# A change to a kernel

A Trainium2 kernel in raw Bass. Each change is traced through the code before it is run; then its result is given, and at the end why.

## The inputs

From the reference program:

~~~python
D_MODEL = 1024
BATCH = 1
SEQ = 256
DEPTH = 2
CHUNK = 64
N_MIXERS = 4
Q_BLOCK = 128
EPS = 1e-6
GMLP_CHUNK = 128
GMLP_WIDTH = 1024
GMLP_GROUPS = 8
GMLP_GROUP_DIM = GMLP_WIDTH // GMLP_GROUPS
DIFF_HEADS = 8
DIFF_HEAD_DIM = 64
DIFF_V_DIM = 2 * DIFF_HEAD_DIM
FOX_HEADS = 16
FOX_HEAD_DIM = 64
RNN_WIDTH = 1280
RNN_BLOCKS = 16
RNN_BLOCK_DIM = RNN_WIDTH // RNN_BLOCKS
RNN_CONV = 4
RGLRU_C = 8.0
D_FF = 2816
FFN_CONV = 3
REL_BUCKETS = 32
REL_MAX_DIST = 128
N_A = (DEPTH - 0 + N_MIXERS - 1) // N_MIXERS
N_B = (DEPTH - 1 + N_MIXERS - 1) // N_MIXERS
N_C = (DEPTH - 2 + N_MIXERS - 1) // N_MIXERS
N_D = (DEPTH - 3 + N_MIXERS - 1) // N_MIXERS
DEPTH_2 = 1
D_MIX = D_MODEL
MLA_HEADS = 8
MLA_NOPE = 64
MLA_ROPE = 32
MLA_V = 64
MLA_Q_RANK = 384
MLA_KV_RANK = 256
ROPE_BASE = 10000.0
MOBA_HEADS = 8
MOBA_HEAD_DIM = 64
MOBA_BLOCK = 256
MOBA_TOPK = 3
FFN_RES = 0.5
NEG_INF = -1e30
D_IN = sum(IN_SPLITS)
D_CAT = MLA_HEADS * MLA_V + MOBA_HEADS * MOBA_HEAD_DIM
def setup_inputs(seed=0):
    out = dict(first_inputs(seed))
    for name, value in second_inputs(seed + 1).items():
        if name != "x":
            out[name + "_2"] = value
    return out
def setup_inputs(seed=0):
    import zlib
    import numpy as np
    out = dict(_drawn_inputs(seed))
    spreads = {}
    factors = {'ffn_conv_b': 4.255,
     'ffn1_norm_2': 8.0,
     'mix_norm_2': 8.0,
     'mla_q_norm_2': 8.0,
     'mla_kv_norm_2': 8.0,
     'ffn2_norm_2': 23.134,
     'final_norm_2': 7.412}
    for name, (base, spread) in spreads.items():
        noise = np.random.default_rng([zlib.crc32(name.encode()), seed]).standard_normal(out[name].shape)
        drawn = base * np.exp(spread * noise) if base else spread * noise
        out[name] = __import__('jax').numpy.asarray(drawn.astype(out[name].dtype))
    for name, factor in factors.items():
        out[name] = (out[name] * factor).astype(out[name].dtype)
    return out
~~~

## The kernel

This version passes the check below. Parts that the changes do not touch are left out, as marked.

~~~python
import math
from contextlib import ExitStack
import concourse.bass as bass
from concourse import mybir
F32 = mybir.dt.float32
F32R = mybir.dt.float32r
I32 = mybir.dt.int32
ALU = mybir.AluOpType
ACT = mybir.ActivationFunctionType
AX_X = mybir.AxisListType.X
P = 128
T = 256
TT = T // P
D = 1024
KT = D // P
FF = 2816
NF = FF // P
W = 1024
RAWS = 5
RING = 8
EPS = 1e-6
NEG = -1.0e30
HEADS = 8
# ... lines 24 to 27 left out
SC = P + T
LAMBDA_INIT = 0.8 - 0.6 * math.exp(-0.3 * 1)
REL = 384
GMLP = 0
FFN0 = GMLP + 3 * KT
DIFF = FFN0 + 3 * NF
FFN1 = DIFF + 4 * KT
FFN2 = FFN1 + 3 * NF
MIX = FFN2 + 3 * NF
FFN3 = MIX + 32
PANELS = FFN3 + 3 * NF
# ... lines 39 to 45 stand in the diff
C_QN = C_LNB + KT
C_KVN = C_QN + Q_RANK // P
C_SUB = C_KVN + KV_RANK // P
C_CONV = C_SUB + 1
N_PAR = C_CONV + 2 * NF * 8
K_ID, K_PERM, K_MASK, K_INV = 0, P, 2 * P, 2 * P + SC
# ... lines 52 to 62 left out
def build_program(nc, io):
    with ExitStack() as ctx:
# ... lines 65 to 68 left out
        def sem(name):
            return ctx.enter_context(nc.semaphore(name))
        raw = sb("raw", [P, RAWS, W])
        WH = sb("w_high", [P, RING, W], F32R)
        WL = sb("w_low", [P, RING, W], F32R)
        h = sb("h", [P, TT, D])
        X2 = sb("x_parts", [P, KT, 2, T], F32R)
        AH = sb("a_high", [P, KT, T], F32R)
        AL = sb("a_low", [P, KT, T], F32R)
# ... lines 78 to 113 left out
        subg = sb("subg", [P, 1])
# ... lines 115 to 117 left out
        Y = ps("Y", [P, 4, 512])
        G = ps("G", [P, 4, 512])
        Z, PB = G[:, 2, :], G[:, 3, :]
        ident = cst[:, K_ID:K_ID + P]
# ... lines 122 to 135 left out
        otok = big2[:].rearrange("p (t e d) -> p t e d", t=TT, e=HEADS)
# ... lines 137 to 146 left out
        CH = [AH[:, k, :] for k in range(4)] + [c4h[:]]
        CL = [AL[:, k, :] for k in range(4)] + [c4l[:]]
        def tok(t):
            return slice(t * P, (t + 1) * P)
        def half(c):
            return slice(c * 512, (c + 1) * 512)
        def x_rows(level, t, i):
            k0, n = PARTS[i]
            return X2[:, k0:k0 + n, level, tok(t)]
        def turned(t, i):
            bank = (Y[:, 0, :], Y[:, 1, :], G[:, 2, :], Y[:, 2, :], Y[:, 3, :], Y[:, 0, :])[3 * t + i]
            n = PARTS[i][1]
# ... lines 159 to 165 stand in the diff
        g0_in, gn_in, gp_in = sem("gain_first_in"), sem("gain_pre_in"), sem("gain_post_in")
        par_in, cst_in, ws_in, rel_in, pos_in, lam_in, out_sem = (
            sem(n) for n in ("par_in", "cst_in", "ws_in", "rel_in", "pos_in", "lam_in", "out_stored"))
        consts = sem("consts_set")
        x0h, x0l, rs0_r, d0_r, r0_ps, r0_r = (
            sem(n) for n in ("x0_high", "x0_low", "rs0_r", "diag0_r", "spread0", "spread0_r"))
        rs7_r = sem("rs7_r")
        fx_ps, fx_r, fx_T = sem("first_two_ps"), sem("first_two_r"), sem("first_two_turned")
        ws_masked, rowsum_r, off_r = sem("ws_masked"), sem("rowsum_r"), sem("off_r")
        relt_ps, relt_r, rel_wr, rel_rd, bias_r = (
            sem(n) for n in ("relt_ps", "relt_r", "rel_written", "rel_read", "bias_r"))
        pos_r, ang_r, sin_r, tab_r, dist_r = (sem(n) for n in ("pos_r", "ang_r", "sin_r", "tables_r", "dist_r"))
        lam_s, lam_e = sem("lam_sums"), sem("lam_exp")
        y_done, y_sq, yg_r, yb_r, y_std, h_r = (
            sem(n) for n in ("y_done", "y_squares", "y_gained", "yb_r", "y_std", "h_r"))
        h_sq0, h_sq1, bt_r, h_std, xn_r, xt_r, xh_r, xl_r, hg_r, out0_r, out1_r = (
            sem(n) for n in ("h_squares0", "h_squares1", "bt_r", "h_std", "xn_r", "x_turned", "xh_r", "xl_r", "h_gained",
                          "out0_r", "out1_r"))
        lw_r, sum_r, tap2, taps, ac_r, pr, hh, hl = (
            sem(n) for n in ("lows_r", "summed", "tap2", "taps_r", "gated", "product", "hid_high", "hid_low"))
        v_ps, vg_r, mv_s, lnsd_r, vhat_r, u_sc, u_r, m_r, vp_r, s_r = (
            sem(n) for n in ("v_first", "vg_r", "mean_var", "lnsd_r", "vhat_r", "u_scaled", "u_r", "mixed_r", "vp_r", "s_r"))
        ah, al = sem("a_high_r"), sem("a_low_r")
        v_r, qk_r, sc_r, nm_r, ex_r, at_r, T_r, pt_r, pv_r, ov_r, ss_r, ot_r = (
            sem(n) for n in ("v_r", "qk_r", "scores_r", "negmax_r", "exp_r", "attn_r", "turned", "turned_r",
                             "pv_r", "ov_r", "ss_r", "out_turned"))
        ssd_r, on_r = sem("ssd_r"), sem("on_r")
        cu_r, csq_r, cms, cstd, cdiag, cbc, ch_r, cl_r, kr_ps, kr_r = (
            sem(n) for n in ("cu_r", "csq_r", "cms", "cstd", "cdiag", "cbc", "ch_r", "cl_r", "kr_ps", "kr_r"))
        kt_rot, cb_r, qu_ps, qt_r, mk_r, mlav_r = (sem(n) for n in ("kt_rot", "cb_r", "qu_ps", "qt_r", "mk_r", "mlav_r"))
        ku_ps = sem("ku_ps")
        dv, pc, ac = sem("vector_chain"), sem("pool_chain"), sem("scalar_chain")
        scratch = nc.dram_tensor("rel_rows", [HEADS, 16 * REL], F32)
# ... lines 199 to 207 left out
        Q_DONE = [(qu_ps, 1), (qu_ps, 2), (qu_ps, 3), (used, MIX + 21)]
        K_DONE = [(ku_ps, 1), (used, MIX + 22), (ku_ps, 2), (used, MIX + 23)]
        def seen_turns(a, m):
# ... lines 211 to 222 stand in the diff
            return y_done, 3 * (b - 1) + 2 * t + c + 1
        def sixth(b, t, i):
            return 6 * (b - 1) + 3 * t + i + 1
# ... lines 226 to 228 left out
            return 2 * (b - 1) + t + 1
        @block.sync
        def _(sp):
# ... lines 232 to 238 stand in the diff
                    sp.wait_ge(xn_r, 6 * (b - 1))
                sp.dma_start(gN[:], io["gains"][G_PRE + b:G_PRE + b + 1, :].to_broadcast([P, D])).then_inc(gn_in, 16)
                if b in POST:
                    if b > 1:
                        sp.wait_ge(h_r, 4 * (b - 1))
                    sp.dma_start(gP[:], io["gains"][G_POST + b - 1:G_POST + b, :].to_broadcast([P, D]))\
                        .then_inc(gp_in, 16)
            def x_part(q):
                sp.dma_start(xT[:, 2 * q:2 * q + 2, :], io["xT"][:, 2 * q:2 * q + 2, :]).then_inc(xt_in[q], 16)
# ... lines 248 to 253 left out
            sp.dma_start(relw, io["rel"]).then_inc(rel_in, 16)
            load(5), load(6)
            for t in range(TT):
                sp.dma_start(h[:, t, :], io["x"][t]).then_inc(x_in[t], 16)
            sp.dma_start(cst[:], io["consts"]).then_inc(cst_in, 16)
            load(7)
            sp.dma_start(wsT, io["w_s"]).then_inc(ws_in, 16)
            sp.dma_start(par[:], io["params"]).then_inc(par_in, 16)
            load(8)
            sp.dma_start(bsrow, io["b_s"].to_broadcast([P, D])).then_inc(ws_in, 16)
            load(9)
            sp.dma_start(posi[:, 0:T], io["pos_row"].to_broadcast([P, T])).then_inc(pos_in, 16)
            sp.dma_start(posi[:, T:T + TT], io["pos_col"]).then_inc(pos_in, 16)
            def table_rows(a):
                src = bass.AP(scratch, P - 1 - 16 * a, [[REL - 1, 16], [16 * REL, HEADS], [1, T]])
                sp.dma_start(bias[16 * a:16 * a + 16, :, P:SC], src).then_inc(rel_rd, 16)
            for n in range(10, PANELS):
                for b in range(1, 8):
                    if n == STARTS[b - 1] + 20:
                        gains(b)
                if n == FFN0 + 2:
                    sp.wait_ge(vp_r, 2)
                    sp.wait_ge(rel_wr, 16)
                    sp.dma_start(lamrow[:].rearrange("p a b -> p (a b)"),
# ... lines 278 to 281 left out
            for t in range(TT):
                for c in range(2):
                    sp.wait_ge((out0_r, out1_r)[c], t + 1)
                    sp.dma_start(io["out"][tok(t), half(c)], xn[:, t, half(c)]).then_inc(out_sem, 16)
            sp.wait_ge(out_sem, 64)
        @block.gpsimd
# ... lines 288 to 298 stand in the diff
            pool.wait_ge(relt_r, 1)
            pool.dma_start(scratch_ap.rearrange("e (r c) -> e r c", c=REL),
                           relt[:].unsqueeze(1).to_broadcast([HEADS, 16, REL])).then_inc(rel_wr, 16)
            pool.wait_ge(ws_in, 32)
            g.memset(wsT.rearrange("p (g t) -> p g t", g=KT)[64:128, :, 0:64], 0.0).then_inc(ws_masked, 1)
# ... lines 304 to 310 left out
            link(g.tensor_scalar(turn, turn, 1.5 * 2 ** 23, None, ALU.subtract))
            rest = 2 * math.pi
            for bits in (6, 15, 24, None):
                part = rest if bits is None else math.floor(rest * 2.0 ** bits) / 2.0 ** bits
                rest -= part
                link(g.tensor_scalar(tmp, turn, part, None, ALU.mult))
                link(g.tensor_tensor(ang, ang, tmp, ALU.subtract))
            g.tensor_scalar(ang, ang, 3.1415925, -3.1415925, ALU.min, ALU.max).then_inc(ang_r, 1)
            for q, c0, n in ((0, 0, P), (1, P, T)):
                d = dist[:, c0:c0 + n]
                up, low = posf[:, 1, :], posf[:, 2, :]
                link(g.tensor_scalar(d, up[:, 0:n], up[:, T + q:T + q + 1], 4096.0, ALU.subtract, ALU.mult))
                link(g.tensor_scalar(tmp[:, 0:n], low[:, 0:n], low[:, T + q:T + q + 1], None, ALU.subtract))
                link(g.tensor_tensor(d, d, tmp[:, 0:n], ALU.add))
                link(g.tensor_scalar(tmp[:, 0:n], d, 0.0, 2.0, ALU.max, ALU.mult))
                link(g.tensor_tensor(d, tmp[:, 0:n], d, ALU.subtract))
            g.tensor_tensor(dist[:], dist[:], cst[:, K_MASK:K_MASK + SC], ALU.subtract).then_inc(dist_r, 1)
            pool.wait_ge(sin_r, 1)
            link(g.tensor_tensor(cosk[:], cosk[:], cosk[:], ALU.mult))
            link(g.tensor_scalar(cosk[:], cosk[:], -2.0, 1.0, ALU.mult, ALU.add))
# ... lines 331 to 346 stand in the diff
            made = [0]
            def upto(last):
                for n in range(made[0], min(last, PANELS - 1) + 1):
                    if n >= RING:
                        act.wait_ge(used, n - RING + 1)
                    act.wait_ge(ld[n % RAWS], 16 * (n // RAWS) + 16)
                    s.copy(WH[:, n % RING, :], raw[:, n % RAWS, :]).then_inc(hi, 1)
                    made[0] = n + 1
            loads = [-1]
            def preload(func):
                loads[0] += 1
                s.activation(junk[:, loads[0]:loads[0] + 1], eps[:], func)
            def y_square(b, t, c):
                act.wait_ge(*y_there(b, t, c))
                s.activation(sqj[:, t, half(c)], Y[:, 2 * t + c, :], ACT.Square,
# ... lines 362 to 367 left out
            def h_rms(b, t):
                for c, done in ((0, h_sq0), (1, h_sq1)):
                    if b:
                        act.wait_ge(h_r, quarter(b, t, c))
                    elif c == 0:
# ... lines 373 to 377 left out
                s.activation(sd2[:, t:t + 1], ss2[:, t, 1:2], ACT.Sqrt, bias=bt[:, t:t + 1], scale=1.0 / D)\
                    .then_inc(h_std, 1)
            def x_high(b, t, i):
                act.wait_ge(xt_r, sixth(b, t, i))
                s.copy(x_rows(0, t, i), turned(t, i)).then_inc(xh_r, 1)
            def boundary(b, func):
                base = STARTS[b]
                if b in POST:
                    y_square(b, 0, 0), y_square(b, 0, 1)
# ... lines 387 to 393 stand in the diff
                x_high(b, 0, 2)
                if b in POST:
                    y_square(b, 1, 1)
                    y_root(b, 1)
                h_rms(b, 1)
                preload(func)
                x_high(b, 1, 0), x_high(b, 1, 1), x_high(b, 1, 2)
            def final_norm():
                for t in range(TT):
# ... lines 403 to 405 left out
                    s.activation(xn[:, t, half(0)], xn[:, t, half(0)], ACT.Copy, scale=rs2[:, t:t + 1])\
                        .then_inc(out0_r, 1)
            def first_two(ph, base):
                for t in range(TT):
# ... lines 410 to 413 left out
                    s.copy(first2[:, t, :], G[:, t, :]).then_inc(fx_r, 1)
# ... lines 415 to 422 left out
            def hidden_high(ph, f):
                act.wait_ge(pr, ph * NF + f + 1)
                s.copy(AH[:, f % KT, :], wc[:, f % 2, 1, 0:T]).then_inc(hh, 1)
# ... lines 426 to 434 left out
            def conv_ffn(ph, base):
                def last_tap(f):
                    if f >= 2:
                        act.wait_ge(sum_r, ph * (NF - 2) + f - 1)
                        src = wa[:, f % 2, 0, 0:T], wa[:, f % 2, 1, 0:T]
                    else:
                        act.wait_ge(fx_T, ph + 1)
                        src = turned_two(f, 0), turned_two(f, 1)
# ... lines 443 to 481 left out
            def exps(a):
                b = a % 2
                act.wait_ge(nm_r, a + 1)
                if a >= 2:
                    act.wait_ge(at_r, a - 1)
                for m in range(2):
                    s.activation(wb[:, b, m, 0:P], wa[:, b, m, 0:P], ACT.Exp, bias=nm[:, b, m:m + 1],
                                 accum_out=sm[:, b, m:m + 1])
                    last = s.activation(wb[:, b, m, P:SC], wa[:, b, m, P:SC], ACT.Exp, bias=nm[:, b, 2 + m:3 + m],
                                        accum_out=sm[:, b, 2 + m:3 + m])
                last.then_inc(ex_r, 1)
            def turned_out(a, m):
                act.wait_ge(T_r, seen_turns(a, m) + 1)
                s.copy(wc[:, a % 2, 1 if a < HEADS else m, :], PB[:, 0:SC]).then_inc(pt_r, 1)
            act.dma_start(g0[:], io["gain_first"]).then_inc(g0_in, 16)
            act.wait_ge(consts, 1)
            def x0_high(q):
                act.wait_ge(xt_in[q], 16)
                for k in (2 * q, 2 * q + 1):
                    s.activation(X2[:, k, 0, :], xT[:, k, :], ACT.Copy, scale=g0[:, k:k + 1]).then_inc(x0h, 1)
# ... lines 502 to 518 left out
            for t in range(TT):
                if t == 1:
                    upto(12)
                    act.wait_ge(used, KT)
# ... lines 523 to 528 left out
            s.activation(lnsd[:], lnmv[:, :, 1], ACT.Sqrt, bias=eps[:]).then_inc(lnsd_r, 1)
# ... lines 530 to 535 left out
            def high_s(k):
                act.wait_ge(s_r, k + 1)
                s.copy(AH[:, k, :], sg[:, k, :]).then_inc(ah, 1)
# ... lines 539 to 552 left out
            s.activation(sink[:], posf[:, 0, 0:T], ACT.Sin)
            s.activation(cosk[:], posf[:, 0, 0:T], ACT.Sin, scale=0.5).then_inc(sin_r, 1)
            preload(ACT.Sqrt)
# ... lines 556 to 566 stand in the diff
                if t == 1:
                    upto(DIFF + 12)
                    act.wait_ge(used, DIFF + 8)
                for c in range(2):
                    s.copy(vg[:, t, half(c)], G[:, 2 * t + c, :]).then_inc(v_r, 1)
            def squares_out(e):
                act.wait_ge(ov_r, e + 1)
                for t in range(TT):
                    last = s.activation(rot[:, t * P:(t + 1) * P], otok[:, t, e, :], ACT.Square,
# ... lines 576 to 616 stand in the diff
            ffn(2, FFN2, False)
            B = MIX
            boundary(5, ACT.Sqrt)
            upto(B + 6)
            act.wait_ge(used, B + 4)
            for t in range(TT):
                s.copy(mobaV[:, t, :], G[:, t, :]).then_inc(v_r, 1)
# ... lines 624 to 629 left out
            for k in range(5):
                col = (C_QN + k) if k < 3 else (C_KVN + k - 3)
                s.activation(CH[k], craw[:, k, :], ACT.Copy, scale=par[:, col:col + 1]).then_inc(ch_r, 1)
            upto(B + 15)
            act.wait_ge(cms, 1)
            s.activation(stdc[:, 0:2], Z[:, 4:6], ACT.Sqrt, bias=eps[:], scale=1.0 / Q_RANK)
            s.activation(stdc[:, 2:4], Z[:, 6:8], ACT.Sqrt, bias=eps[:], scale=1.0 / KV_RANK).then_inc(cstd, 1)
            preload(ACT.Exp)
            upto(B + 17)
            def cast(a):
                act.wait_ge(ot_r, a + 1)
                s.copy(AH[:, a - 4 if a < 12 else a - 12, :], PB[:, 0:T]).then_inc(ah, 1)
# ... lines 642 to 661 left out
            for t in range(TT):
                s.activation(mlaV[:, t, :], G[:, 1 - t, :], ACT.Copy, scale=rtc[:, 2 + t:3 + t]).then_inc(mlav_r, 1)
            upto(B + 31)
            for a in range(12, 16):
# ... lines 666 to 669 left out
                if a < 15:
                    exps(a + 1)
            cast(15)
            preload(ACT.Sqrt)
            upto(B + 35)
            boundary(6, ACT.Silu)
# ... lines 676 to 678 left out
        def _(dve):
            v = nc.vector
            link = linker(dve, dv)
# ... lines 682 to 691 stand in the diff
                    dve.wait_ge(gp_in, 16 * b)
                dve.wait_ge(y_sq, quarter(b, t, c))
                v.tensor_tensor(xn[:, t, half(c)], Y[:, 2 * t + c, :], gP[:, half(c)], ALU.mult).then_inc(yg_r, 1)
# ... lines 695 to 703 left out
            def h_plus_y(b, t):
                for c in range(2):
                    dve.wait_ge(*y_there(b, t, c))
                    v.scalar_tensor_tensor(out=h[:, t, half(c)], in0=Y[:, 2 * t + c, :], scalar=RESIDUAL[b],
# ... lines 708 to 720 left out
            def x_low(b, t, i):
                dve.wait_ge(xh_r, sixth(b, t, i))
                v.tensor_tensor(x_rows(1, t, i), turned(t, i), x_rows(0, t, i).bitcast(F32), ALU.subtract)\
                    .then_inc(xl_r, 1)
            def boundary(b):
                if b in POST:
                    y_gained(b, 0, 0)
                    y_half_mean(b, 0)
                    y_gained(b, 0, 1)
                    h_add(b, 0)
# ... lines 731 to 736 stand in the diff
                    y_gained(b, 1, 0)
                    y_half_mean(b, 1)
                    x_low(b, 0, 2)
                    y_gained(b, 1, 1)
# ... lines 741 to 746 stand in the diff
                for i in range(3):
                    x_low(b, 1, i)
# ... lines 749 to 830 left out
            def evac_qk(a, n_used, scale):
                g = a % 2 if a < HEADS else (a - 7) % 2
                dve.wait_ge(used, n_used)
                v.tensor_scalar(qk[:, a % 2, 0, :], G[:, g, 0:T], scale, None, ALU.mult)
                v.tensor_copy(qk[:, a % 2, 1, :], G[:, g, T:2 * T]).then_inc(qk_r, 1)
# ... lines 836 to 842 stand in the diff
                elif a < 12:
                    for m in range(2):
                        slope = 2.0 ** -(2 * (a - HEADS) + m + 1)
                        last = v.scalar_tensor_tensor(out=out[:, m, :], in0=dist[:], scalar=-slope,
                                                      in1=src[:, m, :], op0=ALU.mult, op1=ALU.add)
                    link(last)
                else:
                    link(v.tensor_tensor(out, src, spread(cst[:, K_MASK:K_MASK + SC], 2), ALU.add))
                v.tensor_reduce(nm[:, b, 0:2], out[:, :, 0:P], AX_X, ALU.max, negate=True)
                v.tensor_reduce(nm[:, b, 2:4], out[:, :, P:SC], AX_X, ALU.max, negate=True).then_inc(nm_r, 1)
            def weigh(a):
                b = a % 2
                dve.wait_ge(ex_r, a + 1)
                if a >= HEADS:
                    v.reciprocal(rs[:, b, :], sm[:, b, :]).then_inc(at_r, 1)
                    return
                link(v.reciprocal(rs[:, b, :], sm[:, b, :]))
                for q in range(2):
                    last = v.scalar_tensor_tensor(out=lamc[:, q:q + 1], in0=sm[:, b, 2 * q:2 * q + 1],
                                                  scalar=rs[:, b, 2 * q + 1:2 * q + 2], in1=lams[:, 0:1],
                                                  op0=ALU.mult, op1=ALU.mult)
                link(last)
                for q, (c0, c1) in enumerate(((0, P), (P, SC))):
                    last = v.scalar_tensor_tensor(out=wc[:, b, 0, c0:c1], in0=wb[:, b, 1, c0:c1],
                                                  scalar=lamc[:, q:q + 1], in1=wb[:, b, 0, c0:c1],
                                                  op0=ALU.mult, op1=ALU.add)
                last.then_inc(at_r, 1)
            def x0_low(q):
                for k in (2 * q, 2 * q + 1):
                    dve.wait_ge(x0h, k + 1)
                    v.scalar_tensor_tensor(out=X2[:, k, 1, :], in0=xT[:, k, :], scalar=g0[:, k:k + 1],
                                           in1=X2[:, k, 0, :].bitcast(F32), op0=ALU.mult, op1=ALU.subtract)\
                        .then_inc(x0l, 1)
# ... lines 876 to 884 left out
            v.tensor_copy(relt, Y[0:HEADS, 3, 0:REL]).then_inc(relt_r, 1)
# ... lines 886 to 903 left out
            for t in range(TT):
# ... lines 905 to 909 left out
                if t == 0:
                    dve.wait_ge(r0_ps, 1)
                    v.tensor_copy(rkvs[:], Y[:, 2, 0:T]).then_inc(r0_r, 1)
# ... lines 913 to 931 left out
            def scale_u(k):
                dve.wait_ge(used, KT + 2 * k + 2)
# ... lines 934 to 944 left out
            def a_low(k):
                dve.wait_ge(ah, k + 1)
                v.tensor_tensor(AL[:, k, :], sg[:, k, :], AH[:, k, :].bitcast(F32), ALU.subtract).then_inc(al, 1)
            def mixed_in(k0, k1):
# ... lines 949 to 955 left out
                dve.wait_ge(vp_r, 1 if k1 < KT else 2)
# ... lines 957 to 963 left out
            mixed_in(4, KT)
# ... lines 965 to 972 left out
            boundary(1)
            dve.wait_ge(lam_in, 16)
# ... lines 975 to 986 stand in the diff
                for t in range(TT):
                    last = v.tensor_scalar(otok[:, t, e, :], Z[:, T + t * P:T + (t + 1) * P],
                                           rs[:, e % 2, 2 * t:2 * t + 1], None, ALU.mult)
                last.then_inc(ov_r, 1)
            def inverse_rms(first, end, n):
                dve.wait_ge(ssd_r, n)
                link(v.reciprocal(ssr[:, :, first:end], ssd[:, :, first:end]))
            def norm_head(e):
                for t in range(TT):
                    last = v.tensor_scalar(otok[:, t, e, :], otok[:, t, e, :], ssr[:, t, e:e + 1], None, ALU.mult)
# ... lines 997 to 1037 stand in the diff
            ffn(2, FFN2, False)
            boundary(5)
            upto(MIX + 9)
            B = MIX
            for k in range(3):
                dve.wait_ge(used, B + 4 + 2 * k + 2)
                if k < 2:
                    v.tensor_copy(craw[:, 2 * k:2 * k + 2, :],
                                  G[:, 2 + k, :].rearrange("p (m t) -> p m t", m=2)).then_inc(cu_r, 1)
                    upto(B + 11 + 2 * k)
                else:
                    v.tensor_copy(craw[:, 4, :], Y[:, 0, 0:T])
                    v.tensor_copy(krt[:], Y[:, 0, T:2 * T]).then_inc(cu_r, 1)
            for k in range(5):
                dve.wait_ge(ch_r, k + 1)
                col = (C_QN + k) if k < 3 else (C_KVN + k - 3)
                v.scalar_tensor_tensor(out=CL[k], in0=craw[:, k, :], scalar=par[:, col:col + 1],
                                       in1=CH[k].bitcast(F32), op0=ALU.mult, op1=ALU.subtract).then_inc(cl_r, 1)
            upto(B + 14)
            dve.wait_ge(dist_r, 1)
# ... lines 1058 to 1086 left out
            def low_out(a):
                dve.wait_ge(ah, HEADS + a + 1)
                k = a - 4 if a < 12 else a - 12
                v.tensor_tensor(AL[:, k, :], PB[:, 0:T], AH[:, k, :].bitcast(F32), ALU.subtract).then_inc(al, 1)
# ... lines 1091 to 1130 left out
            weigh(12)
            upto(B + 31)
            for a in range(12, 16):
                if a < 15:
                    combine(a + 1)
# ... lines 1136 to 1139 left out
                if a < 15:
                    weigh(a + 1)
            low_out(15)
            upto(B + 35)
            boundary(6)
            ffn(3, FFN3, False)
            final_norm()
        @block.tensor
# ... lines 1148 to 1154 stand in the diff
                return mm(out, WL[:, j, c:c + w], xh, start=False, stop=last, skip_group_check=skip)
            def tile_out(n, out):
                ready(n)
                for k in range(KT):
# ... lines 1159 to 1168 stand in the diff
            def values(b, n, q, out, t):
                ready(n)
# ... lines 1171 to 1184 stand in the diff
                ready(n)
                j = n % RING
                xh, xl = AH[:, slot, tok(t)], AL[:, slot, tok(t)]
                three = ((xh, WH, first, False), (xl, WH, False, False), (xh, WL, False, last))
                if last:
                    for c in range(2):
                        for x, w, start, stop in three:
                            end = mm(Y[:, 2 * t + c, :], x, w[:, j, half(c)], start=start, stop=stop)
                        end.then_inc(used if t == 1 and c == 1 else y_done, 1)
                    return
                for x, w, start, stop in three:
                    for c in range(2):
                        end = mm(Y[:, 2 * t + c, :], x, w[:, j, half(c)], start=start, stop=stop)
                if t == 1:
                    end.then_inc(used, 1)
            def turn_x(b, t, i):
                pe.wait_ge(xn_r, sixth(b, t, i))
# ... lines 1202 to 1205 left out
            def tail(b, slots, early, hooks=None):
                hooks = hooks or {}
                last = len(slots) - 1
                def part(i, t):
# ... lines 1210 to 1244 left out
            def ffn(ph, base, b):
# ... lines 1246 to 1254 left out
                first_four(b, [G[:, 0, :], G[:, 1, :]], fx_ps)
                turn_first(0)
                for i, (kind, f) in enumerate(FFN_ORDER[4:-6]):
# ... lines 1258 to 1260 left out
                    if kind == "d":
                        hidden_seen(f if f else 1)
                        rows(n, f % KT, 0, f == 0, False)
                        rows(n, f % KT, 1, f == 0, False)
# ... lines 1265 to 1269 left out
                tail(b + 1, [f % KT for f in last], b < 6,
                     {(i, 0): (lambda f=f: hidden_seen(f)) for i, f in enumerate(last)})
            def scores(a):
# ... lines 1273 to 1284 stand in the diff
                last.then_inc(sc_r, 1)
            def turn(a, m):
                if a < HEADS:
# ... lines 1288 to 1292 left out
                if a >= 10 and m == 0:
                    pe.wait_ge(al, HEADS + (12 if a == 12 else a - 1))
                src = wc[:, a % 2, 0, :] if a < HEADS else wb[:, a % 2, m, :]
                for c in range(3):
                    last = nc.tensor.transpose(PB[:, c * P:(c + 1) * P], src[:, c * P:(c + 1) * P], ident)
# ... lines 1298 to 1328 left out
            for k in range(KT):
                if k == 2:
                    pe.wait_ge(off_r, 1)
                if k == 6:
                    pe.wait_ge(vhat_r, 1)
                    for g in range(KT):
                        for n in range(TT):
                            last = mm(G[:, g // 2, (g % 2) * T + n * P:(g % 2) * T + (n + 1) * P],
# ... lines 1337 to 1339 left out
                tile_out(GMLP + 8 + k, Y[:, (2, 0, 1, 3)[k // 2], (k % 2) * T:(k % 2 + 1) * T])
            def gated(k):
                pe.wait_ge(al, k + 1)
            pe.wait_ge(u_r, 3)
            for k in range(3):
                gated(k)
                rows(GMLP + 16 + k, k, 0, k == 0, False)
            pe.wait_ge(u_r, 4)
            for k in range(3):
                rows(GMLP + 16 + k, k, 1, k == 0, False)
            tail(1, range(3, KT), False, {(i, 0): (lambda k=3 + i: gated(k)) for i in range(5)})
            ffn(0, FFN0, 1)
            value_panels(2, 0, (0,))
            for i in range(3):
                turn_x(2, 1, i)
# ... lines 1355 to 1360 stand in the diff
                else:
# ... lines 1362 to 1408 stand in the diff
            ffn(1, FFN1, 3)
            ffn(2, FFN2, 4)
            B = MIX
            first_four(5, [G[:, 0, :], G[:, 1, :]])
            for k in range(6):
                tile_out(B + 4 + k, (G[:, 2, :], G[:, 3, :], Y[:, 0, :])[k // 2][:, (k % 2) * T:(k % 2 + 1) * T])
            def column_sums():
# ... lines 1416 to 1423 left out
                mm(Y[:, 3, 0:T], cst[:, K_PERM:K_PERM + P], krt[:], start=True, stop=True).then_inc(kr_ps, 1)
# ... lines 1425 to 1429 left out
            def moba_pair(j):
                if j < 2:
                    pe.wait_ge(v_r, 6 - j)
                else:
                    pe.wait_ge(qk_r, HEADS + j - 1)
                for m in range(2):
                    tile_out(B + 10 + 2 * j + m, G[:, (j + 1) % 2, m * T:(m + 1) * T])
            def mla_q(u):
                if u == 0:
                    pe.wait_ge(cl_r, 5)
                if u < 2:
                    pe.wait_ge(qk_r, 11 + u)
# ... lines 1442 to 1482 left out
            def pair_out(a):
                pe.wait_ge(ov_r, a + 1)
                if a in (11, 15):
                    pe.wait_ge(al, HEADS + a)
# ... lines 1487 to 1490 left out
                last.then_inc(ot_r, 1)
            def out_split(k):
                pe.wait_ge(al, 2 * HEADS + k + 1)
# ... lines 1494 to 1512 left out
            pe.wait_ge(nm_r, 13)
            out_rows(0)
            pe.wait_ge(mlav_r, 2)
            for a in range(12, 15):
                turn(a, 0)
                pe.wait_ge(nm_r, a + 1)
# ... lines 1519 to 1640 left out
~~~

## The check

Each version is built for the chip and then run in the instruction-level simulator with its race detector on. The run must end, and the outputs must be finite and agree with the reference within bounds. A version can fail by a data race, a semaphore race, a deadlock, NaN or inf, wrong values, a read of memory that it has not written, or a refusal by the build. The simulator fills memory that was never written with NaN and refuses most reads of bytes that still belong to an earlier tile.

## Change 1, to the kernel above

~~~diff
--- before.py
+++ after.py
@@ -39,7 +39,6 @@
 STARTS = [GMLP, FFN0, DIFF, FFN1, FFN2, MIX, FFN3, PANELS]
 POST = (1, 2, 3, 4)
 RESIDUAL = {5: 0.5, 6: 1.0, 7: 0.5}
-BY_POOL = [STARTS[b] + i for b in range(1, 7) for i in (3, 4)]
 PARTS = ((0, 2), (2, 2), (4, 4))
 C_LNG = 0
 C_LNB = C_LNG + KT
@@ -159,7 +158,7 @@
             return bank[:, 0:n * P].rearrange("p (j q) -> p j q", j=n)
         ld = [sem(f"landed{s}") for s in range(RAWS)]
         hi = sem("high_split")
-        lo, lo_pool = sem("low_split"), sem("low_split_pool")
+        lo = sem("low_split")
         used = sem("panels_used")
         x_in = [sem(f"x_in{t}") for t in range(TT)]
         xt_in = [sem(f"xT_in{q}") for q in range(4)]
@@ -211,12 +210,16 @@
             return a if a < HEADS else HEADS + 2 * (a - HEADS) + m
         def gate_up(f):
             return G[:, 2 * (f % 2):2 * (f % 2) + 2, :]
+        def head_turned(e):
+            return G[:, 2, 0:T] if e < 3 else G[:, e % 2, 0:T]
+        def score_banks(a):
+            if a in (7, 13, 14, 15):
+                return G[:, 0:2, :]
+            if a == 12:
+                return Y[:, 0:2, :]
+            return Y[:, 2:4, :] if a % 2 or a == 6 else Y[:, 0:2, :]
         def turned_two(f, m):
             return Y[:, 1 + f, m * T:(m + 1) * T]
-        def low_made(n):
-            if n in BY_POOL:
-                return lo_pool, BY_POOL.index(n) + 1
-            return lo, n + 1 - sum(m < n for m in BY_POOL)
         def y_there(b, t, c):
             if t == 1 and c == 1:
                 return used, STARTS[b]
@@ -232,7 +235,7 @@
             panels = io["panels"]
             def load(n):
                 if n >= RAWS:
-                    sp.wait_ge(*low_made(n - RAWS))
+                    sp.wait_ge(lo, n - RAWS + 1)
                 sp.dma_start(raw[:, n % RAWS, :], panels[n]).then_inc(ld[n % RAWS], 16)
             def gains(b):
                 if b > 1:
@@ -288,11 +291,6 @@
         def _(pool):
             link = linker(pool, pc)
             g = nc.gpsimd
-            def low_parts(b):
-                for n in BY_POOL[2 * (b - 1):2 * b]:
-                    pool.wait_ge(hi, n + 1)
-                    g.tensor_tensor(WL[:, n % RING, :], raw[:, n % RAWS, :], WH[:, n % RING, :].bitcast(F32),
-                                    ALU.subtract).then_inc(lo_pool, 1)
             g.memset(ones[:], 1.0)
             g.memset(eps[:], EPS).then_inc(consts, 1)
             pool.wait_ge(consts, 1)
@@ -331,16 +329,12 @@
             link(g.tensor_scalar(facq[0:QD, :], cosk[0:QD, :], QD ** -0.5, None, ALU.mult))
             g.tensor_scalar(facq[QD:P, :], sink[QD:P, :], QD ** -0.5, None, ALU.mult).then_inc(tab_r, 1)
             pool.wait_ge(tab_r, 1)
-            low_parts(1)
             pool.wait_ge(rel_rd, 16 * 8)
             link(g.memset(bias[0:64, :, SC - 64:SC], NEG))
             g.tensor_copy(bias[:, :, 0:P], bias[:, :, SC - P:SC]).then_inc(bias_r, 1)
-            for b in range(2, 6):
-                low_parts(b)
             pool.wait_ge(kr_r, 1)
             g.tensor_copy(kT[ROT:P, :, :], krt[ROT:P, :].unsqueeze(1).to_broadcast([P - ROT, HEADS, T]))\
                 .then_inc(kt_rot, 1)
-            low_parts(6)
         @block.scalar
         def _(act):
             s = nc.scalar
@@ -387,7 +381,8 @@
                     y_root(b, 0)
                     upto(base + 3)
                 h_rms(b, 0)
-                upto(base + 4)
+                if b not in POST:
+                    upto(base + 3)
                 x_high(b, 0, 0), x_high(b, 0, 1)
                 if b in POST:
                     y_square(b, 1, 0)
@@ -556,11 +551,9 @@
             upto(FFN0 + 2)
             boundary(1, ACT.Gelu_apprx_tanh)
             ffn(0, FFN0, True)
+            boundary(2, ACT.Exp)
             act.wait_ge(lam_s, 1)
-            preload(ACT.Exp)
             s.activation(lams[:, 2:4], lams[:, 0:2], ACT.Exp).then_inc(lam_e, 1)
-            preload(ACT.Sqrt)
-            boundary(2, ACT.Exp)
             upto(DIFF + 11)
             act.wait_ge(v_ps, 2)
             for t in range(TT):
@@ -576,41 +569,53 @@
                                         accum_out=ss[:, t, e:e + 1])
                 return last
             def rms_out(first, end, n):
-                preload(ACT.Sqrt)
                 act.wait_ge(ac, n)
                 s.activation(ssd[:, :, first:end], ss[:, :, first:end], ACT.Sqrt, bias=eps[:], scale=1.0 / P)\
                     .then_inc(ssd_r, 1)
             def high_head(e):
                 act.wait_ge(ot_r, e + 1)
-                s.activation(AH[:, e, :], G[:, e % 2, 0:T], ACT.Copy, scale=subg[:]).then_inc(ah, 1)
+                s.activation(AH[:, e, :], head_turned(e), ACT.Copy, scale=subg[:]).then_inc(ah, 1)
             upto(DIFF + 14)
             for k in range(HEADS):
-                upto(DIFF + 16 + 2 * k)
                 if k >= 2:
                     turned_out(k - 2, 0)
+                if k == 5:
+                    preload(ACT.Sqrt)
+                    rms_out(0, 3, 1)
+                    preload(ACT.Exp)
+                elif k < 7:
+                    if k == 6:
+                        high_head(0)
+                    upto(DIFF + 16 + 2 * k)
+                else:
+                    high_head(2)
+                    upto(DIFF + 29)
                 if k >= 1:
                     exps(k - 1)
                 if k >= 2:
                     last = squares_out(k - 2)
-                    if k == 5:
+                    if k in (4, 7):
                         last.then_inc(ac, 1)
+                if k == 5:
+                    upto(DIFF + 26)
                 if k == 6:
-                    rms_out(0, 4, 1)
-                    preload(ACT.Exp)
-            high_head(0), high_head(1)
+                    high_head(1)
+            exps(7)
             turned_out(6, 0)
-            exps(7)
-            high_head(2)
-            squares_out(6)
-            upto(DIFF + 31)
+            preload(ACT.Sqrt)
+            rms_out(3, 6, 2)
+            squares_out(6).then_inc(ac, 1)
+            rms_out(6, 7, 3)
             turned_out(7, 0)
             high_head(3)
+            upto(DIFF + 30)
+            high_head(4)
             squares_out(7).then_inc(ac, 1)
-            rms_out(4, HEADS, 2)
-            for e in range(4, HEADS):
+            rms_out(7, HEADS, 4)
+            upto(DIFF + 31)
+            for e in range(5, HEADS):
                 high_head(e)
-                upto(DIFF + min(29 + e, 34))
-            upto(DIFF + 34)
+                upto(DIFF + 27 + e)
             boundary(3, ACT.Gelu_apprx_tanh)
             ffn(1, FFN1, True)
             boundary(4, ACT.Silu)
@@ -682,10 +687,9 @@
             made = [0]
             def upto(last):
                 for n in range(made[0], min(last, PANELS - 1) + 1):
-                    if n not in BY_POOL:
-                        dve.wait_ge(hi, n + 1)
-                        v.tensor_tensor(WL[:, n % RING, :], raw[:, n % RAWS, :], WH[:, n % RING, :].bitcast(F32),
-                                        ALU.subtract).then_inc(lo, 1)
+                    dve.wait_ge(hi, n + 1)
+                    v.tensor_tensor(WL[:, n % RING, :], raw[:, n % RAWS, :], WH[:, n % RING, :].bitcast(F32),
+                                    ALU.subtract).then_inc(lo, 1)
                     made[0] = n + 1
             def y_gained(b, t, c):
                 if t == 0 and c == 0:
@@ -731,6 +735,8 @@
                 else:
                     h_plus_y(b, 0)
                 half_mean(b, 0)
+                if b in POST:
+                    upto(STARTS[b] + 3)
                 x_normed(b, 0)
                 x_low(b, 0, 0), x_low(b, 0, 1)
                 if b in POST:
@@ -741,6 +747,7 @@
                     h_add(b, 1)
                 else:
                     x_low(b, 0, 2)
+                    upto(STARTS[b] + 3)
                     h_plus_y(b, 1)
                 half_mean(b, 1)
                 x_normed(b, 1)
@@ -836,7 +843,7 @@
             def combine(a):
                 b = a % 2
                 dve.wait_ge(sc_r, a + 1)
-                src = (G[:, 0:2, :] if a > 12 else Y[:, 2 * b:2 * b + 2, :])[:, :, 0:SC]
+                src = score_banks(a)[:, :, 0:SC]
                 out = wa[:, b, :, :]
                 if a < HEADS:
                     link(v.tensor_tensor(out, src, spread(bias[:, a, :], 2), ALU.add))
@@ -975,12 +982,13 @@
             link(v.tensor_tensor(lamp, lamrow[:, 0:4:2, :], lamrow[:, 1:4:2, :], ALU.mult))
             v.tensor_reduce(lams[:, 0:2], lamp, AX_X, ALU.add).then_inc(lam_s, 1)
             v.tensor_scalar(subg[:], par[:, C_SUB:C_SUB + 1], 1.0 - LAMBDA_INIT, None, ALU.mult)
+            dve.wait_ge(dist_r, 1)
             ffn(0, FFN0, True)
+            boundary(2)
+            upto(DIFF + 14)
             dve.wait_ge(lam_e, 1)
             v.scalar_tensor_tensor(out=lams[:, 0:1], in0=lams[:, 3:4], scalar=-LAMBDA_INIT, in1=lams[:, 2:3],
                                    op0=ALU.add, op1=ALU.subtract)
-            boundary(2)
-            upto(DIFF + 14)
             dve.wait_ge(bias_r, 1)
             def head_values(e):
                 dve.wait_ge(pv_r, e + 1)
@@ -997,41 +1005,52 @@
                 last.then_inc(on_r, 1)
             def low_head(e):
                 dve.wait_ge(ah, HEADS + e + 1)
-                v.scalar_tensor_tensor(out=AL[:, e, :], in0=G[:, e % 2, 0:T], scalar=subg[:],
+                v.scalar_tensor_tensor(out=AL[:, e, :], in0=head_turned(e), scalar=subg[:],
                                        in1=AH[:, e, :].bitcast(F32), op0=ALU.mult, op1=ALU.subtract).then_inc(al, 1)
             for k in range(HEADS):
-                if k == HEADS - 1:
-                    inverse_rms(0, 4, 1)
-                    for e in range(4):
-                        norm_head(e)
                 evac_qk(k, DIFF + 10 + 2 * k, DIFF_D ** -0.5)
-                if k < HEADS - 1:
+                if k == 6:
+                    low_head(0)
+                elif k < 5:
                     upto(DIFF + 15 + 2 * k)
                 if k >= 1:
                     combine(k - 1)
-                if k == HEADS - 1:
-                    head_values(5)
-                else:
+                if k == 5:
+                    inverse_rms(0, 3, 1)
+                    norm_head(0)
+                if k == 7:
+                    low_head(2)
+                if k < 5 or k == 6:
                     upto(DIFF + 16 + 2 * k)
-                    if k >= 2:
-                        head_values(k - 2)
+                if k >= 2:
+                    head_values(k - 2)
+                if k == 7:
+                    combine(7)
                 if k >= 1:
                     weigh(k - 1)
-            combine(7)
-            low_head(0), low_head(1)
+                if k == 5:
+                    norm_head(1), norm_head(2)
+                    upto(DIFF + 26)
+                if k == 6:
+                    low_head(1)
+            upto(DIFF + 29)
+            weigh(7)
             head_values(6)
-            weigh(7)
-            low_head(2)
+            inverse_rms(3, 6, 2)
+            for e in range(3, 6):
+                norm_head(e)
+            inverse_rms(6, 7, 3)
+            norm_head(6)
+            low_head(3)
+            head_values(7)
+            low_head(4)
+            upto(DIFF + 30)
+            inverse_rms(7, HEADS, 4)
+            norm_head(7)
             upto(DIFF + 31)
-            head_values(7)
-            low_head(3)
-            inverse_rms(4, HEADS, 2)
-            for e in range(4, HEADS):
-                norm_head(e)
-            for e in range(4, HEADS):
+            for e in range(5, HEADS):
                 low_head(e)
-                upto(DIFF + min(29 + e, 34))
-            upto(DIFF + 34)
+                upto(DIFF + 27 + e)
             boundary(3)
             ffn(1, FFN1, True)
             boundary(4)
@@ -1148,7 +1167,7 @@
         def _(pe):
             mm = nc.tensor.matmul
             def ready(n):
-                pe.wait_ge(*low_made(n))
+                pe.wait_ge(lo, n + 1)
             def product(out, j, c, w, xh, xl, first, last, skip=False):
                 mm(out, WH[:, j, c:c + w], xh, start=first, stop=False, skip_group_check=skip)
                 mm(out, WH[:, j, c:c + w], xl, start=False, stop=False, skip_group_check=skip)
@@ -1159,10 +1178,12 @@
                     last = product(out, n % RING, k * P, P, X2[:, k, 0, :], X2[:, k, 1, :], k == 0, k == KT - 1)
                 last.then_inc(used, 1)
             def wide_tile(n, out):
-                ready(n)
+                pe.wait_ge(hi, n + 1)
                 for k in range(KT):
                     mm(out, WH[:, n % RING, k * P:(k + 1) * P], X2[:, k, :, :], start=k == 0, stop=False,
                        skip_group_check=True)
+                ready(n)
+                for k in range(KT):
                     last = mm(out[:, 0:T], WL[:, n % RING, k * P:(k + 1) * P], X2[:, k, 0, :], start=False,
                               stop=k == KT - 1, skip_group_check=True)
                 last.then_inc(used, 1)
@@ -1171,14 +1192,19 @@
                 j = n % RING
                 for k2 in range(2):
                     k = 2 * q + k2
+                    part = sixth(b, t, min(k // 2, 2))
                     if b:
-                        pe.wait_ge(xl_r, sixth(b, t, min(k // 2, 2)))
+                        pe.wait_ge(xh_r, part)
                     else:
-                        pe.wait_ge(x0l, k + 1)
+                        pe.wait_ge(x0h, k + 1)
                     hic, loc = WH[:, j, half(k2)], WL[:, j, half(k2)]
                     xh, xl = X2[:, k, 0, tok(t)], X2[:, k, 1, tok(t)]
                     mm(out, xh, hic, start=k == 0, stop=False)
                     mm(out, xh, loc, start=False, stop=False)
+                    if b:
+                        pe.wait_ge(xl_r, part)
+                    else:
+                        pe.wait_ge(x0l, k + 1)
                     last = mm(out, xl, hic, start=False, stop=k == KT - 1)
                 return last
             def rows(n, slot, t, first, last):
@@ -1273,12 +1299,13 @@
                 b = a % 2
                 if a < 12:
                     pe.wait_ge(qk_r, a + 1)
+                if a == 6:
+                    pe.wait_ge(nm_r, 6)
                 for m in range(2):
+                    out = score_banks(a)[:, m, :]
                     if a < 12:
-                        out = Y[:, 2 * b + m, :]
                         q, k = qk[64 * m:64 * m + 64, b, 0, :], qk[64 * m:64 * m + 64, b, 1, :]
                     else:
-                        out = Y[:, m, :] if a == 12 else G[:, m, :]
                         q, k = qT[:, 2 * (a - 12) + m, :], kT[:, 2 * (a - 12) + m, :]
                     mm(out[:, 0:P], q[:, 0:P], k[:, 0:P], start=True, stop=True)
                     last = mm(out[:, P:SC], q[:, P:T], k[:, :], start=True, stop=True)
@@ -1355,6 +1382,18 @@
             value_panels(2, 0, (1,))
             value_panels(2, 4, (0,)).then_inc(v_ps, 1)
             value_panels(2, 4, (1,))
+            def head_out(e):
+                pe.wait_ge(on_r, e + 1)
+                if e in (1, 2) or e > 4:
+                    pe.wait_ge(al, HEADS + (e if e < 3 else e - 1))
+                for t in range(TT):
+                    last = nc.tensor.transpose(head_turned(e)[:, tok(t)], otok[:, t, e, :], ident)
+                last.then_inc(ot_r, 1)
+            def head_split(e):
+                pe.wait_ge(al, HEADS + e + 1)
+            def head_rows(e, t):
+                head_split(e)
+                rows(DIFF + 24 + e, e, t, e == 0, False)
             for k in range(HEADS):
                 if k >= 2:
                     pe.wait_ge(qk_r, k - 1)
@@ -1362,47 +1401,37 @@
                     pe.wait_ge(v_r, k + 1)
                 for m in range(2):
                     tile_out(DIFF + 8 + 2 * k + m, G[:, k % 2, m * T:(m + 1) * T])
+                    if k == 7 and m == 0:
+                        head_out(1)
+                if k >= 6:
+                    head_out(0 if k == 6 else 2)
                 if k >= 2:
                     turn(k - 2, 0)
                 if k == 1:
                     pe.wait_ge(v_r, 4)
                 if k >= 1:
                     scores(k - 1)
+                if k == 7:
+                    head_rows(0, 0)
                 if k >= 2:
                     weigh_values(k - 2, 0)
-            def head_out(e):
-                pe.wait_ge(on_r, e + 1)
-                if e >= 2:
-                    pe.wait_ge(al, HEADS + e - 1)
-                else:
-                    pe.wait_ge(qk_r, HEADS)
-                for t in range(TT):
-                    last = nc.tensor.transpose(G[:, e % 2, t * P:(t + 1) * P], otok[:, t, e, :], ident)
-                last.then_inc(ot_r, 1)
-            def head_split(e):
-                pe.wait_ge(al, HEADS + e + 1)
-            def head_rows(e, t):
-                head_split(e)
-                rows(DIFF + 24 + e, e, t, e == 0, False)
             scores(7)
-            head_out(0), head_out(1)
+            head_rows(1, 0)
+            head_rows(2, 0)
             turn(6, 0)
             pe.wait_ge(nm_r, HEADS - 1)
-            head_rows(0, 0)
+            head_rows(0, 1)
             weigh_values(6, 0)
-            head_out(2)
-            head_rows(1, 0)
-            head_rows(2, 0)
+            head_rows(1, 1)
             turn(7, 0)
+            pe.wait_ge(nm_r, HEADS)
             head_out(3)
-            pe.wait_ge(nm_r, HEADS)
-            head_rows(0, 1)
+            head_rows(2, 1)
             weigh_values(7, 0)
-            head_rows(1, 1)
-            head_rows(2, 1)
+            head_out(4)
             tail(3, range(3, HEADS), False,
                  {(0, 0): lambda: head_split(3),
-                  (1, 0): lambda: (head_out(4), head_out(5), head_split(4)),
+                  (1, 0): lambda: (head_out(5), head_split(4)),
                   (2, 0): lambda: (head_out(6), head_split(5)),
                   (3, 0): lambda: (head_out(7), head_split(6)),
                   (4, 0): lambda: head_split(7)})
~~~

### Trace

1. Hunks, in order.
 - `BY_POOL`, `lo_pool` and `low_made` go, so every low split counts on `lo`.
 - `head_turned` puts heads 0 to 2 in `G[:, 2, 0:T]` and the others in `G[:, e % 2, 0:T]`. `score_banks` puts scores 6 in Y2/Y3 and scores 7 in G0/G1.
 - The SP load waits on `lo`. Pool loses `low_parts`.
 - The ACT boundary stops at `base + 3`. The `lam_s` work moves after boundary 2. The DIFF head loop is rescheduled, with `ac` counts 1 to 4.
 - DVE takes all low splits, gains `upto(STARTS[b] + 3)`, waits `dist_r` earlier, and has its DIFF loop reordered.
 - On PE, `wide_tile` and `values` wait in two stages, `scores(6)` waits `nm_r` 6, and `head_out` and `head_rows` move into the loop.

2. Panel counts. DVE increments `lo` once per panel in order, so `lo >= n + 1` means panel n. SP's `lo >= n - RAWS + 1` protects raw slot n % 5, because that low split followed the matching `hi`. ACT waits `used >= n - RING + 1` before rewriting WH. `wide_tile` still calls `ready(n)` before its single `used` increment, so both WH and WL are protected. The counts hold.

3. Could the DVE's new boundary wait close a cycle? With POST, x_normed(b,0) already needed `h_std`, which ACT issued after its own `upto(base + 3)`. Before boundary 3 both engines have reached DIFF+34 = FFN1+2, so panel FFN1+3 needs `lo` for FFN1-2, already made. For b = 5 and 6 the ACT prefix is shorter than before, and DVE's `upto` follows `x_low(b, 0, 2)`. No cycle shows in the printed lines. The later FFN `upto` calls are left out.

4. Looser `values` waits. `xh @ hic` and `xh @ loc` need only the high part, and `xl_r` precedes the third product. In DIFF, t=1 writes G2, which was `turned(0, 2)`. `turn_x(2, 1, i)` had already waited for `xn_r` of t=1, which DVE raises after `x_low(b, 0, 2)`, so DVE has finished reading G2. FFN outputs begin in G0/G1, which are not turned banks. This closes.

5. `lams`: ACT reads elements 0:2 and writes 2:4 before `lam_e`. DVE overwrites element 0 only after that wait, and `weigh(0)` comes later. The `dist_r` wait depends only on Pool's early work in the printed lines. The DIFF part has fewer preloads than before (three against five), so the junk index does not grow.

6. DIFF progress, d = DIFF. At k=5, `ssd_r` 1 comes from squares 0 to 2, whose last increment is at k=4. DVE makes `on_r` 1 to 3. At k=6, PE tiles d+20 and d+21 run, then `head_out(0)`. ACT takes `turned_out(4)`, `high_head(0)`, panels up to d+28, then `exps(5)`. DVE can take `low_head(0)` and combine(5). At k=7, `head_out(1)` after tile d+22 lets ACT finish `high_head(1)` and DVE `low_head(1)`, which releases `head_out(2)`. The last trip reaches scores(7), combine(7) and `exps(7)`. The increments for `ac` come after squares 2, 5, 6 and 7, matching waits 1 to 4. The tail's `upto(d+34)` needs `used` d+27, supplied by `head_rows(2, 1)`. No deadlock appears.

7. Score banks. Scores(6) reuses Y2/Y3 after `nm_r` 6, which is combine(5). `head_rows(0, 0)` uses Y0/Y1, last read by combine(4), which precedes evac 6 and `qk_r` 7. Rows for t=1 wait for `nm_r` 7. Scores(7) waits for `qk_r` 8, so both QK evacuations are finished. `head_out(3)` into G1 waits for `nm_r` 8. Heads 5, 6 and 7 wait for `low_head` 3, 4 and 5. These are ordered.

8. Does weigh(7) before `head_values(6)` expose Z to `weigh_values(7)`? `at_r` 8 no longer covers that read. PE, however, runs `head_out(3)` first, and its `on_r` 4 comes from `norm_head(3)`, after `head_values(6)`. That line closes it. Moving combine(7) ahead of weigh(6) is also safe for `wa[1]`: weigh(5) had waited for `exps(5)`.

9. Bank G2. `Z` is `G[:, 2, :]`. Value sums use columns T to 2T, as `head_values` reads, and heads 0 to 2 now use columns 0 to T. The bytes are disjoint but the bank is one. The Trainium skill's PSUM page says two engines on one bank and quadrant at once collide even at disjoint columns, and that ordering must go by bank.

10. What orders `head_out(0)` against `head_values(3)`? DVE at k=5 issues `norm_head(0)`, then `head_values(3)`, a read of G2. PE at k=6 waits `qk_r` 5, runs two tiles whose panels were split by k=3, and enters `head_out(0)` with only `on_r` 1. That increment precedes the read. The two tiles make overlap less likely but are not a wait. The same hole exists between `head_out(1)` and `head_values(4)`: `on_r` 2 and `al` 9 both precede that read.

11. What orders `high_head(0)` against `weigh_values(4)`? PE issues `head_out(0)`, turn(4), scores(5), `weigh_values(4)`. ACT issues `turned_out(4)`, which raises `pt_r`, and immediately after it `high_head(0)`, a read of G2 on all partitions. The transposed weights that `turned_out(4)` makes let PE start writing G2. Scores(5) waits only `qk_r` 6, from before `low_head(0)`. `at_r` 5 is from k=5. Nothing printed makes PE wait for `al` 9 before this write; the first `al` 9 wait is in `head_out(1)`, one trip later. DVE's `low_head(0)` read is equally exposed. The natural timing starts both sides from `pt_r` 5.

12. Trip k=7 repeats it: `turned_out(5)` precedes `high_head(2)`, while `weigh_values(5)` follows turn(5). `head_rows(0, 0)` waits only for `al` 9, so it does not cover head 2, which needs `al` 11. The body of `weigh_values` is left out and unchanged by the diff; its unseen waits cannot be quoted. Its known inputs do not order these new reads.

13. Weighing. Panel counts, progress and byte reuse hold. The remaining fault is shared bank G2 between PE writes and ACT or DVE reads, first possible at `head_out(0)` against `head_values(3)`, and likeliest at `weigh_values(4)` against `high_head(0)`. Bytes stay disjoint, so wrong values are a less likely first report. The forecast is an unordered PSUM bank access, with doubt over the unprinted waits of `weigh_values`.

Verdict before the run: it fails with a data race (chance of passing: 38 in 100).

### Result

The version failed with a data race.

~~~text
PsumBankConflict: PSUM bank conflict (core 0): PE WRITE(G) and the earlier DVE READ(G) both use PSUM bank 6, partitions 0-31, and nothing orders them: the earlier instruction is DVE instruction #449 and engine PE is only synchronized with DVE instructions through #447.
Prior Instruction I-3988 : DVE TensorScalarPtr out=[dt.float32@big2_set+1408:[[2048, 128], [1, 128]]] in=[dt.float32@G_set+1408:[[2048, 128], [1, 128]], dt.float32@rs_set+6:[[8, 128], [1, 1]]] op0=AluOpType.mult reverse0=False op1=AluOpType.bypass reverse1=False apply_transpose=False is_tensor_scalar_addr=False is_scalar_tensor_tensor=False is_tensor_tensor_scan=False negate_second_output=False  update:S[ov_r]++1
Current Instruction I-7895 :  PE Matmult wait:S[on_r]>=1 out=[dt.float32@G_set+1024:[[2048, 128], [1, 128]]] in=[dt.float32@cst_set:[[641, 128], [1, 128]], dt.float32@big2_set:[[2048, 128], [1, 128]]] start_tensor_calc=True stop_tensor_calc=True is_transpose=True tile_size=(128, 128) tile_position=(0, 0) 
~~~

## Trying a fix

Step 10 found it: DVE #449 is `head_values(3)` at t=1, while `on_r` 1 reaches only #447, `norm_head(0)`. Bank 6 is G2. `head_out(0)` and `head_out(1)` need `ov_r` 4 and 5; steps 11 and 12 need `al` 9 and 11 before `weigh_values`.

~~~diff
--- before.py
+++ after.py
@@ -1385,4 +1385,6 @@
             def head_out(e):
                 pe.wait_ge(on_r, e + 1)
+                if e < 2:
+                    pe.wait_ge(ov_r, e + 4)
                 if e in (1, 2) or e > 4:
                     pe.wait_ge(al, HEADS + (e if e < 3 else e - 1))
@@ -1414,4 +1416,6 @@
                 if k == 7:
                     head_rows(0, 0)
+                if k >= 6:
+                    pe.wait_ge(al, HEADS + (1 if k == 6 else 3))
                 if k >= 2:
                     weigh_values(k - 2, 0)
~~~

The waits order G2 reads before PE's next write, and `al` 10 already covers `head_values(4)` for `head_out(2)`. No cycle appears: `head_out(0)` and `turn(4)` precede the `al` 9 wait, and `scores(6)`, which `combine(6)` needs before `low_head(2)`, precedes the `al` 11 wait. The remaining risk is a hidden fault in the left-out lines, such as an FFN write under the looser `wide_tile` wait, so a pass is likely but not certain. Chance of passing: 77 in 100.

The patched version passed the check.

The pass confirms that the two waits together leave no conflict that this check reports. Neither hunk was tested alone, and the need for the `al` waits rests partly on the left-out body of `weigh_values`; the patched version was not run on a chip. It is a cure that keeps the banks. By the printed code, `norm_head(0)` after `head_values(3)` would also order the first pair; that was not run.

## Why change 1 failed

PSUM must be ordered by bank and quadrant, not by address; the rule is that of the Trainium skill's PSUM page, and the check applies it. Before the change `head_out` wrote G0 or G1, so the turned heads did not share the value bank. If the accesses overlap on a chip, the page gives an error and, for most colliding reads, wrong data. How often they would overlap was not measured.

The trace in hindsight. Steps 9 and 10 decided it: the bank rule, and an `on_r` count raised before the read. Both hold.

The report stops at the first pair. The second pair of step 10 and the conflicts of steps 11 and 12 were therefore not reported on their own. The patched version orders them all, but the runs do not show which of its waits beyond that for `ov_r` 4 were needed. The doubt in step 13 over the left-out body of `weigh_values` does not touch the reported pair.

To carry over. When an output moves into the unused columns of a PSUM bank, list every reader and writer of that bank in the same quadrants, whatever their columns, and find the wait or chain of waits that orders each pair on two different engines. A semaphore raised before a later read on the same engine does not cover that read.
